# A change to a kernel

A Trainium2 kernel in Tile. Each change is traced through the code before it is run; then its result is given, and at the end why.

## The inputs

From the reference program:

~~~python
D_MODEL = 1024
BATCH = 1
SEQ = 1024
DEPTH = 1
DEC_BATCH = 8
DEC_SEQ = 8
PAST_LEN = 8192
PAGE_SIZE = 128
EPS = 1e-6
POOL_WINDOWS = (2, 4, 8, 16)
N_POOL_GROUPS = len(POOL_WINDOWS)
D_POOL = D_MODEL // 2
POOL_GROUP = D_POOL // N_POOL_GROUPS
POOL_BUF = max(POOL_WINDOWS) - 1
SSM_EXPAND = 2
D_INNER = SSM_EXPAND * D_MODEL
HEAD_DIM = 64
N_HEADS = D_INNER // HEAD_DIM
N_BC_GROUPS = 4
HEADS_PER_GROUP = N_HEADS // N_BC_GROUPS
D_STATE = 128
CONV_W = 4
D_XBC = D_INNER + 2 * N_BC_GROUPS * D_STATE
CHUNK = 128
N_BRANCH = 2
SPLITS = (D_POOL, 2 * D_POOL, 2 * D_POOL + D_INNER, 2 * D_POOL + D_INNER + D_XBC,
          2 * D_POOL + D_INNER + D_XBC + N_HEADS)
IN_COLS = 2 * D_POOL + D_INNER + D_XBC + N_HEADS + N_BRANCH * D_MODEL
kernel_name = "pool_ssd_gated_hybrid_step"
_drawn_inputs = setup_inputs
def setup_inputs(seed: int = 0) -> dict:
    key = jax.random.key(seed)
    ks = jax.random.split(key, 24)
    nrm = lambda k, shape, s: jax.random.normal(k, shape, jnp.float32) * s
    dt0 = jnp.exp(jax.random.uniform(ks[13], (DEPTH, N_HEADS), jnp.float32, np.log(1e-3), np.log(1e-1)))
    return {
        "x_prompt": nrm(ks[0], (BATCH, SEQ, D_MODEL), 1.0),
        "x_sample": nrm(ks[1], (DEC_BATCH, DEC_SEQ, D_MODEL), 1.0),
        "state_pool": nrm(ks[2], (DEPTH, DEC_BATCH, POOL_BUF, D_POOL), 1.0),
        "state_conv": nrm(ks[3], (DEPTH, DEC_BATCH, CONV_W - 1, D_XBC), 1.0),
        "state_ssm": nrm(ks[4], (DEPTH, DEC_BATCH, N_HEADS, HEAD_DIM, D_STATE), 0.5),
        "c_prompt": nrm(ks[5], (BATCH, D_MODEL), 1.0),
        "c_sample": nrm(ks[6], (DEC_BATCH, D_MODEL), 1.0),
        "w_ada": nrm(ks[7], (DEPTH, D_MODEL, 3 * D_MODEL), 0.5 * D_MODEL ** -0.5),
        "b_ada": nrm(ks[8], (DEPTH, 3 * D_MODEL), 0.02),
        "norm_g": 1.0 + nrm(ks[9], (DEPTH, D_MODEL), 0.05),
        "w_in": nrm(ks[10], (DEPTH, D_MODEL, IN_COLS), D_MODEL ** -0.5),
        "conv_w": nrm(ks[11], (DEPTH, CONV_W, D_XBC), CONV_W ** -0.5),
        "conv_b": nrm(ks[12], (DEPTH, D_XBC), 0.02),
        "dt_bias": dt0 + jnp.log(-jnp.expm1(-dt0)),
        "a_log": jnp.log(jax.random.uniform(ks[14], (DEPTH, N_HEADS), jnp.float32, 1.0, 16.0)),
        "d_skip": 1.0 + nrm(ks[15], (DEPTH, N_HEADS), 0.1),
        "ssm_norm_g": 1.0 + nrm(ks[16], (DEPTH, D_INNER), 0.05),
        "pool_w": nrm(ks[17], (DEPTH, N_POOL_GROUPS, POOL_GROUP, POOL_GROUP), POOL_GROUP ** -0.5),
        "pool_scale": 1.0 + nrm(ks[18], (DEPTH, D_POOL), 0.1),
        "w_pool_out": nrm(ks[19], (DEPTH, D_POOL, D_MODEL), D_POOL ** -0.5),
        "w_ssm_out": nrm(ks[20], (DEPTH, D_INNER, D_MODEL), D_INNER ** -0.5),
        "w_o": nrm(ks[21], (DEPTH, D_MODEL, D_MODEL), D_MODEL ** -0.5),
        "final_g": 1.0 + nrm(ks[22], (D_MODEL,), 0.05),
    }
def setup_inputs(seed=0):
    import zlib
    import numpy as np
    out = dict(_drawn_inputs(seed))
    spreads = {}
    factors = {'d_skip': 8.0, 'ssm_norm_g': 7.011, 'pool_scale': 5.987}
    for name, (base, spread) in spreads.items():
        noise = np.random.default_rng([zlib.crc32(name.encode()), seed]).standard_normal(out[name].shape)
        drawn = base * np.exp(spread * noise) if base else spread * noise
        out[name] = __import__('jax').numpy.asarray(drawn.astype(out[name].dtype))
    for name, factor in factors.items():
        out[name] = (out[name] * factor).astype(out[name].dtype)
    return out
~~~

## The kernel

This version passes the check below. Parts that the changes do not touch are left out, as marked.

~~~python
from contextlib import ExitStack
import concourse.bass as bass
import concourse.tile as tile
from concourse import mybir
from concourse.masks import make_identity
from concourse._compat import with_exitstack
F32 = mybir.dt.float32
F32R = mybir.dt.float32r
AF = mybir.ActivationFunctionType
ALU = mybir.AluOpType
PSUM = bass.MemoryType.PSUM
DRAM = bass.MemoryType.DRAM
PRI = 0
PRIO = 2000
PW = (1,)
RAW = 3
# ... lines 17 to 24 left out
P = 128
D = 1024
KT = D // P
SEQ = 1024
NB = 8
NS = 64
T = SEQ + NS
DI = 2048
NH = 32
NG = 4
DP = 512
DX = 3072
CH = 128
NC = SEQ // CH
# ... lines 39 to 42 left out
GB = ((0, 384), (384, 352), (736, 352))
WINS = (2, 4, 8, 16)
HF, SB = T // 2, T // 4
FAR = 1e30
# ... lines 47 to 53 left out
):
    nc = tc.nc
    uid = [0]
    def nm(s):
        uid[0] += 1
        return f"{s}_{uid[0]}"
    cp = ctx.enter_context(tc.tile_pool(name="cp", bufs=1))
    wp = ctx.enter_context(tc.tile_pool(name="wp", bufs=3))
# ... lines 62 to 66 left out
    def open_(name, bufs, side="left"):
# ... lines 68 to 71 left out
        for _ in range(n):
# ... lines 73 to 75 left out
    right = tc.tile_pool(name="tf", bufs=1, side="right", reuse_waits="tile")
    tfp = right.__enter__()
    def H(shape=(P, T), dt=F32R):
        return hp.tile(list(shape), dt, tag="H", name=nm("H"))
    def PB():
        return psB.tile([P, 512], F32, tag="ps", name=nm("ps"))
    def PA():
        return psA.tile([P, 512], F32, tag="mm", name=nm("mm"))
    def const(shape, name, dt=F32):
        return cp.tile(shape, dt, tag=name, name=name)
    load = nc.sync.dma_start
    store_ = nc.scalar.dma_start
    mm = nc.tensor.matmul
    act = nc.scalar.activation
    V = nc.vector
    ident = const([P, P], "ident")
# ... lines 92 to 95 left out
    nc.gpsimd.affine_select(blk, blk, [[8, NB]], ALU.is_ge, 0.0, base=7, channel_multiplier=-1)
# ... lines 97 to 124 left out
    def split(raw, ncols=P):
        hi = wp.tile([P, 4, P], F32R, tag="whi", name=nm("whi"), bufs=4)
        lo = wp.tile([P, 4, P], F32R, tag="wlo", name=nm("wlo"), bufs=4)
# ... lines 128 to 130 left out
    def raw_(shape=(P, 4, P)):
        return wp.tile(list(shape), F32, tag="raw", name=nm("raw"), bufs=RAW)
    def prep(src, nk, gain=None):
# ... lines 134 to 164 left out
        px = PB()
# ... lines 166 to 177 left out
        for half in range(2):
# ... lines 179 to 181 left out
    tf = [None] * KT
    def x0_turn(k, after=None):
# ... lines 184 to 186 left out
        tf[k] = tfp.tile([P, T], F32, tag="tf", name=nm("tf"), bufs=8)
# ... lines 188 to 196 left out
        for half in range(2):
# ... lines 198 to 208 left out
    for half in range(2):
# ... lines 210 to 221 left out
    def h_group(g3):
# ... lines 223 to 228 left out
        for k in range(KT):
# ... lines 230 to 235 left out
            hi = hh_[k][:, o:o + w]
# ... lines 237 to 253 left out
                    low(k - LAG)
            else:
                low(k)
        if g3 == 0:
            for k in range(KT - LAG, KT):
# ... lines 259 to 264 stand in the diff
                hi, lo = w[k // 4]
                a, b = hi[:, k % 4, :], lo[:, k % 4, :]
                mm(ps[:, :n], a, rh[k][:, o:o + n], start=(k == 0), stop=False)
                mm(ps[:, :n], a, rl[k][:, o:o + n], start=False, stop=False)
# ... lines 269 to 274 stand in the diff
    def late_loads():
        va = sm.tile([120, P], F32, tag="stc", name="va")
        load(va[0:96, :], conv_w[0].rearrange("k (m p) -> (k m) p", p=P))
        load(va[96:120, :], conv_b[0].rearrange("(m p) -> m p", p=P))
        V.memset(dtb, 0.0)
# ... lines 280 to 289 left out
    def dram(name, shape):
        return dr.tile(list(shape), F32, tag=name, name=name)
    acs_d, E_d, dts_d = dram("acs_d", [NH, T]), dram("E_d", [NH, T]), dram("dts_d", [P, T])
    gs_d = [dram(f"gs{m}", [P, T]) for m in range(8)]
    gp_d = [dram(f"gp{m}", [P, T]) for m in range(8)]
    m1_d = [dram(f"m1{m}", [P, T]) for m in range(8)]
# ... lines 296 to 301 stand in the diff
        return lambda k, s: (hh_[4 * j + k][:, sl(s)], hl_[4 * j + k][:, sl(s)])
    def s_part(lst):
        return lambda k, s: (lst[k][:, 0, SB * s:SB * s + SB], lst[k][:, 1, SB * s:SB * s + SB])
    def combine():
        L_, R_ = slice(0, HF), slice(HF, T)
# ... lines 307 to 309 left out
        def part(lst, k, src, gps=False):
            lst[k] = hp.tile([P, 2, HF], F32R, tag="H", name=nm("S"))
            parts(src, lst[k][:, 0], lst[k][:, 1], gps)
        for k in range(4):
            a, b = tf[k], tf[k + 4]
            V.tensor_tensor(b[:, R_], a[:, R_], b[:, R_], ALU.add)
            V.tensor_tensor(a[:, R_], a[:, L_], a[:, R_], ALU.subtract)
# ... lines 317 to 323 stand in the diff
            part(S1, k, b[:, R_])
        for k in range(4):
            parts(tf[k + 4][:, L_], hh_[k][:, R_], hl_[k][:, R_], True)
    def pair_w(c0, c1):
        def run():
            with tc.high_priority(PRI):
                raws = []
                for j in range(2):
                    r = pa.tile([P, 4, 2, P], F32, tag="rawA", name=nm("rawA"), bufs=3)
                    rows_ = w_in[0, j * 512:(j + 1) * 512]
                    if c1 == c0 + P:
                        load(r, rows_[:, c0:c0 + 2 * P].rearrange("(k p) (t c) -> p k t c", p=P, c=P))
                    else:
                        for t, c in enumerate((c0, c1)):
                            load(r[:, :, t], rows_[:, c:c + P].rearrange("(k p) c -> p k c", p=P))
                    raws.append(r)
                b11, b12, b21, b22 = raws[0][:, :, 0], raws[0][:, :, 1], raws[1][:, :, 0], raws[1][:, :, 1]
                def diff(eng, x, y):
                    t = raw_()
                    eng.tensor_tensor(t, x, y, ALU.subtract)
                    return t
                w = [split(b11)]
                t1 = diff(V, b12, b11)
                t2 = diff(V, b22, t1)
                w.append(split(t2))
# ... lines 349 to 357 stand in the diff
                mm(p, hi, ah, start=(k == 0), stop=False)
                mm(p, hi, al, start=False, stop=False)
                mm(p, lo, ah, start=False, stop=(k == 3))
            with tc.high_priority(PRI):
                use(s, p)
    def strassen(w, d0, d1):
        def tmp(tag):
            return pa.tile([P, 2, SB], F32, tag=tag, name=nm(tag))
        def add(x, y):
# ... lines 367 to 385 left out
    def pair(c0, c1, f0, f1):
        def run(w):
            its = [f0, f1]
            strassen(w, *[next(it) for it in its])
            for it in its:
                for _ in it:
                    pass
        return (pair_w(c0, c1), run)
    def to_dram(func, dst):
        def done(o, n, comb, buf):
            s = (o % HF) // SB
            comb(buf[:, s])
            act(buf[:, s], buf[:, s], func)
            if s:
                store_(dst[:, o + n - HF:o + n], buf.rearrange("p s n -> p (s n)"))
        yield done
    def dt_w():
        raw = [raw_() for _ in range(2)]
# ... lines 404 to 430 left out
        def done(o, n, comb, buf):
            e = min(o + n, SEQ) - o
            comb(up[:, 15 + o:15 + o + e], 0, e)
            if e < n:
                comb(us[:, :, 15:23], e, n, lambda t: t.rearrange("p (b t) -> p b t", t=8))
# ... lines 436 to 476 left out
    def zp_unit(gi):
        sz = GA([P, T])
        def done(o, n, comb, buf):
            comb(sz[:, o:o + n])
            act(sz[:, o:o + n], sz[:, o:o + n], AF.Silu)
# ... lines 482 to 484 left out
    def first_unit(w):
        tags = iter(("s1", "u2", "u3", "c2", "s1", "u2"))
        def sink(dst):
            def done(o, n, ps):
                buf = pa.tile([P, HF], F32, tag=next(tags), name=nm("g0"))
                act(buf[:, :n], ps[:, :n], AF.Sigmoid)
                store_(dst[:, o:o + n], buf[:, :n])
# ... lines 492 to 498 left out
    CW_ = SEQ + 3 + 11 * NB
    def conv_unit(mc, dst):
        rp = GA([P, CW_ + 8])
# ... lines 502 to 508 left out
        def done(o, n, comb, buf):
            e = min(o + n, SEQ) - o
            comb(rp[:, 3 + o:3 + o + e], 0, e)
            if e < n:
                comb(seg[:, :, 3:11], e, n, lambda t: t.rearrange("p (b t) -> p b t", t=8))
# ... lines 514 to 518 left out
        nc.tensor.transpose(ps[:27, :P], t27, ident)
        o27 = sm.tile([27, P], F32, tag="o27", name=nm("o27"))
        act(o27, ps[:27, :P], AF.Copy)
        store_(new_conv_p[0, 0, :, mc * P:(mc + 1) * P], o27[0:3])
# ... lines 523 to 529 stand in the diff
        s64 = sm.tile([P, NB, 8], F32, tag="rsm", name=nm("s64"))
        act(d[:, :SEQ], d[:, :SEQ], AF.Silu)
        act(s64, d[:, SEQ + 3:CW_].rearrange("p (b t) -> p b t", t=11)[:, :, 0:8], AF.Silu)
        store_(dst[:, :SEQ], d[:, :SEQ])
        store_(dst[:, SEQ:], s64.rearrange("p b t -> p (b t)"))
    def dt_end():
        nc.gpsimd.memset(mask, 1.0)
        nc.gpsimd.affine_select(mask, mask, [[1, P]], ALU.is_ge, 0.0, base=0, channel_multiplier=-1)
        nc.gpsimd.memset(maskS, 1.0)
        nc.gpsimd.affine_select(maskS, maskS, [[8, NB], [1, 8]], ALU.is_ge, 0.0, base=0, channel_multiplier=-1)
# ... lines 540 to 543 left out
        F = 9 * NH
        s0 = sp.tile([P, 8 * P], F32, tag="dec", name="s0", bufs=2)
        s1 = sp.tile([P, NS], F32, tag="bt", name="s1", bufs=2)
        load(s0, dts_d[:, :SEQ])
        load(s1, dts_d[:, SEQ:])
        def tmp(tag, bufs):
            return sp.tile([P, 512], F32, tag=tag, name=nm(tag), bufs=bufs)[:, :F]
        x = tmp("xd", 2)
        for c0 in (0, 4, 8):
# ... lines 553 to 555 left out
            cs = range(c0, min(c0 + 4, 9))
            for c in cs:
                n = P if c < 8 else NS
                nc.tensor.transpose(ps[:n, (c - c0) * P:(c - c0 + 1) * P], s0[:, c * P:c * P + n] if c < 8 else s1, ident)
# ... lines 560 to 566 stand in the diff
        V.tensor_scalar(q, e, 2.0, None, ALU.add)
        V.reciprocal(q, q)
        V.tensor_tensor(e, e, q, ALU.mult)
        V.tensor_tensor(s2, e, e, ALU.mult)
# ... lines 571 to 586 left out
        pt = PB()
        mm(pt[:, :256], ones, a[:, :256], start=True, stop=True)
        mm(pt[:NS, 256:F], blkS, a[:NS, 256:F], start=True, stop=True)
        ac = acT.rearrange("p c h -> p (c h)")
        wd = wdT.rearrange("p c h -> p (c h)")
        for n, f in ((P, slice(0, 256)), (NS, slice(256, F))):
# ... lines 593 to 603 stand in the diff
        V.tensor_copy(wd3.rearrange("p a h -> p (a h)"), ps[:96, :2 * NH])
        act(Elb.rearrange("p c h -> p (c h)"), pt[:, :256], AF.Exp, scale=-1.0)
        for c0 in range(0, 9, 4):
            cs = range(c0, min(c0 + 4, 9))
            n = sum(P if c < 8 else NS for c in cs)
            ps = PB()
            for c in cs:
                m = P if c < 8 else NS
                nc.tensor.transpose(ps[:NH, (c - c0) * P:(c - c0) * P + m], acT[:m, c, :], ident[:m, :m])
# ... lines 613 to 621 stand in the diff
        m = 4 * g + 2 * i
        return pair(cc(m), cc(m + 1), conv_unit(m, xbc_d[g][:, 2 * i]), conv_unit(m + 1, xbc_d[g][:, 2 * i + 1]))
    def bcpair(g):
        return pair(cc(16 + g), cc(20 + g), conv_unit(16 + g, xbc_d[g][:, 4]), conv_unit(20 + g, xbc_d[g][:, 5]))
# ... lines 626 to 631 left out
    gpairs += [gpair(C_G + D + m * P, AF.Sigmoid, gs_d[m:m + 2]) for m in range(2, 8, 2)]
    light = zpairs + gpairs
    heavy = [upair(3)]
    for g in range(NG):
# ... lines 636 to 642 stand in the diff
        nxt = 0
        done_w = 0
        for i, (pf, run) in enumerate(units):
            if pf is not None:
                while nxt < len(widx) and nxt <= done_w + ahead:
                    pend[widx[nxt]] = units[widx[nxt]][0]()
                    nxt += 1
                done_w += 1
                run(pend.pop(i))
            else:
                run(None)
    def plain(f):
        return (None, lambda w: f())
    def weave(main, side):
        out, j = [], 0
        for i, u in enumerate(main):
            out.append(u)
            e = (i + 1) * len(side) // len(main)
            out += side[j:e]
            j = e
        return out
    def to_conv():
        nonlocal right
        right.__exit__(None, None, None)
        right = tc.tile_pool(name="ga", bufs=1, side="right", reuse_waits="tile")
        gas.append(right.__enter__())
    def to_ssd():
        nonlocal right, sp, mask, maskS, blkS, dtT, acT, wdT, wd3, blk3, Elb
        right.__exit__(None, None, None)
        right = tc.tile_pool(name="sp", bufs=2, side="right", reuse_waits="tile")
        sp = right.__enter__()
        def one(shape, name):
            return sp.tile(shape, F32, tag=name, name=name, bufs=1)
        mask, maskS, blkS = one([P, P], "mask"), one([NS, NB, 8], "maskS"), one([NS, NS], "blkS")
        dtT, acT, wdT = one([P, 9, NH], "dtT"), one([P, 9, NH], "acT"), one([P, 9, NH], "wdT")
        wd3, blk3, Elb = one([96, 2, NH], "wd3"), one([96, 4], "blk3"), one([P, NC, NH], "Elb")
        with tc.high_priority(PRIO):
            dt_end()
    sp = mask = maskS = blkS = dtT = acT = wdT = wd3 = blk3 = Elb = None
    h_group(0)
    x_norm(1)
    x_norm(2)
# ... lines 685 to 692 stand in the diff
    yp4 = open_("yp4", 4)
    ck = open_("ck", 1)
    def G(shape=(P, T), dt=F32):
        return gp.tile(list(shape), dt, tag="G", name=nm("G"))
    def R(shape=(P, T), dt=F32):
        return gp.tile(list(shape), dt, tag="R", name=nm("R"), bufs=2)
    def Y4(dt=F32R):
        return yp4.tile([P, 4, T], dt, tag="Y", name=nm("Y"))
    sq_acc = gp.tile([P, T], F32, tag="sq", name="sq_acc", bufs=1)
    acc = [None] * 8
    yh, yl = [None] * NG, [None] * NG
# ... lines 704 to 707 left out
    def gate_w(i):
        half, kk = divmod(i, 2)
        out = []
        for r in range(4):
            tag = ("raw", "raw", "whi", "wlo")[r]
            raw = wp.tile([P, 512], F32, tag=tag, name=nm("gw"), bufs=RAW if r < 2 else 4)
# ... lines 714 to 717 left out
    def gate_part(i):
        half, kk = divmod(i, 2)
        def run(w):
            if kk == 0:
                pg[0] = PB()
            for r in range(4):
                mm(pg[0][32 * r:32 * r + 32, :], scT[:, 4 * kk + r, :], w[r], start=(kk == 0), stop=(kk == 1))
            if kk:
                if half == 0:
                    g4.append(G([P, D]))
# ... lines 728 to 733 stand in the diff
        load(bg, b_ada[0, 2 * D:3 * D].partition_broadcast(NB + 1))
        for r in range(4):
            store_(gate_r[r], g4[0][32 * r:32 * r + NB + 1, :])
            gr = G([NB + 1, D])
# ... lines 738 to 740 left out
    def p_split():
        ph, pl = Y4(), Y4()
        for gi in range(4):
            y = R()
            load(y, yp_d[gi])
            act(ph[:, gi], y, AF.Copy)
            V.tensor_tensor(pl[:, gi], y, ph[:, gi].bitcast(F32), ALU.subtract)
        ph_.extend(ph[:, gi] for gi in range(4))
        pl_.extend(pl[:, gi] for gi in range(4))
    ph_, pl_ = [], []
    def P_unit(m):
        def run(w):
            sg = R()
# ... lines 754 to 926 stand in the diff
            acc[m] = G()
            def done(o, n, ps, a=acc[m]):
                act(a[:, o:o + n], ps[:, :n], AF.Copy)
        else:
# ... lines 931 to 951 stand in the diff
    def M(shape=(P, T), dt=F32):
        return mp.tile(list(shape), dt, tag="m", name=nm("m"))
    rstd = sq_acc
    for o, n in BLK:
# ... lines 956 to 964 left out
    def wo_prep(k, mem):
        if k < 4:
            hi, lo = w4[0][:, k, :D], w4[1][:, k, :D]
        else:
            hi, lo = mem((P, D), F32R), mem((P, D), F32R)
        for half in range(2):
            c = slice(half * 512, half * 512 + 512)
# ... lines 972 to 978 stand in the diff
        act(sh[:, 0:NS], acc[k][:, SEQ:], AF.Copy)
        V.tensor_tensor(sh[:, NS:P], acc[k][:, SEQ:], sh[:, 0:NS].bitcast(F32), ALU.subtract)
        def sample_mm():
            for part in wo[k]:
# ... lines 983 to 986 left out
        hi, lo = mem((P, SEQ), F32R), mem((P, SEQ), F32R)
# ... lines 988 to 991 left out
    def m_done(m):
        r = R()
        load(r, gs_d[m])
        nc.gpsimd.tensor_tensor(r, r, rstd, ALU.mult)
        mt = M()
        load(mt, m1_d[m])
        a = acc[m]
# ... lines 999 to 1011 stand in the diff
                m_split(m, M if m < 4 else G)
            if m < 6:
                with tc.high_priority(PRIO):
                    samples[m]()
        return (pf, run)
    run_units([tail_unit(m) for m in range(8)])
    y4 = [Y4(), Y4()]
    slots = [y[:, q] for y in y4 for q in range(4)]
    def late(shape, dt=F32R):
# ... lines 1021 to 1027 left out
        return wp.tile([P, 512], F32, tag=tag, name=nm("half"), bufs=4)
# ... lines 1029 to 1036 left out
    for half in range(2):
# ... lines 1038 to 1047 left out
        for half in range(2):
# ... lines 1049 to 1053 left out
        for half in range(2):
# ... lines 1055 to 1057 left out
        act(xs_, gsm, AF.Square, accum_out=sso[:, 8:9])
# ... lines 1059 to 1064 left out
        for half in range(2):
            store_(ysr[:, half * 512:half * 512 + 512], gsm[64 * half:64 * half + 64])
    sample = sample_rows()
    for i in range(8):
# ... lines 1069 to 1076 left out
            q, s3 = gp.tile([P, T], F32, tag="sq", name="q", bufs=1)[:, :D], const([P, 4], "s3")
        rl = sso[:, i:i + 1]
# ... lines 1079 to 1116 left out
def kernel(**inputs):
# ... lines 1118 to 1122 left out
    for name in _INS:
        a = _np.ascontiguousarray(inputs[name])
        arrays[f"in_{name}"] = a
        args.append(nc.dram_tensor(f"in_{name}", a.shape, mybir.dt.from_np(a.dtype), kind="ExternalInput").ap())
    for i, (shape, dtype) in enumerate(_OUTS):
        dt = mybir.dt.from_np(_np.dtype(dtype))
        args.append(nc.dram_tensor(f"out_{i}", shape, dt, kind="ExternalOutput").ap())
# ... lines 1130 to 1133 left out
~~~

## The check

Each version is built for the chip and then run in the instruction-level simulator with its race detector on. The run must end, and the outputs must be finite and agree with the reference within bounds. A version can fail by a data race, a semaphore race, a deadlock, NaN or inf, wrong values, a read of memory that it has not written, or a refusal by the build. The simulator fills memory that was never written with NaN and refuses most reads of bytes that still belong to an earlier tile. Tile gives a tile its slot at its first write; tiles of one tag take their slots in the order in which the code first writes them, while other ready work may be reordered; a deadlock over slots is found when the kernel is built.

## Change 1, to the kernel above

~~~diff
--- before.py
+++ after.py
@@ -259,6 +259,9 @@
                 hl_[k] = H()
                 low(k)
     def gemm(w, rh, rl, nk, done, blocks=GB):
+        for _ in gemm_(w, rh, rl, nk, done, blocks):
+            pass
+    def gemm_(w, rh, rl, nk, done, blocks=GB):
         for o, n in blocks:
             ps = PA()
             for k in range(nk):
@@ -269,6 +272,7 @@
                 mm(ps[:, :n], b, rh[k][:, o:o + n], start=False, stop=(k == nk - 1))
             with tc.high_priority(PRI):
                 done(o, n, ps)
+            yield
     dtb = const([P, 2], "dtb")
     Dv = const([P, 16], "Dv")
     cvT = pa.tile([P, 120], F32, tag="cvT", name="cvT")
@@ -296,6 +300,7 @@
     yp_d = [dram(f"yp{m}", [P, T]) for m in range(4)]
     z_d = [dram(f"z{g}", [P, 4, T]) for g in range(NG)]
     xbc_d = [dram(f"xbc{g}", [P, 6, T]) for g in range(NG)]
+    ys_d = [dram(f"ys{g}", [P, 4, NS]) for g in range(NG)]
     S2, S1, S3 = [None] * 4, [None] * 4, [None] * 4
     def a_part(i, j):
         sl = lambda s: slice(HF * i + SB * s, HF * i + SB * s + SB)
@@ -317,7 +322,7 @@
             V.tensor_tensor(a[:, L_], b[:, R_], a[:, L_], ALU.subtract)
             part(S2, k, a[:, L_])
         for k in range(4):
-            part(S3, k, tf[k][:, R_], True)
+            part(S3, k, tf[k][:, R_])
         for k in range(4):
             a, b = tf[k], tf[k + 4]
             V.tensor_tensor(b[:, L_], b[:, L_], a[:, L_], ALU.subtract)
@@ -349,9 +354,11 @@
                 w += [split(diff(nc.gpsimd, b22, b12)), split(t1), split(b21), split(diff(nc.gpsimd, t2, b21)), split(b22)]
             return w
         return run
+    turn = [0]
     def product(w, A, use):
         for s in range(2):
-            p = PA()[:, :SB]
+            turn[0] ^= 1
+            p = (PA if turn[0] else PB)()[:, :SB]
             for k in range(4):
                 hi, lo = w[0][:, k], w[1][:, k]
                 ah, al = A(k, s)
@@ -523,7 +530,7 @@
         store_(new_conv_s[0, :, :, mc * P:(mc + 1) * P], o27[3:27])
         n = CW_ - 3
         d = GA([P, CW_])
-        V.tensor_scalar(d[:, :n], rp[:, 0:n], cvT[:, mc:mc + 1], cvT[:, 96 + mc:97 + mc], ALU.mult, ALU.add)
+        act(d[:, :n], rp[:, 0:n], AF.Identity, scale=cvT[:, mc:mc + 1], bias=cvT[:, 96 + mc:97 + mc])
         for k in range(1, 4):
             V.scalar_tensor_tensor(d[:, :n], rp[:, k:k + n], cvT[:, 24 * k + mc:24 * k + mc + 1], d[:, :n],
                                    ALU.mult, ALU.add)
@@ -560,7 +567,7 @@
             V.tensor_reduce(x[:, c0 * NH:(c0 + len(cs)) * NH].rearrange("p (c h) -> p c h", h=NH),
                             ps[:, :len(cs) * P].rearrange("p (c r h) -> p c h r", r=4, h=NH),
                             axis=mybir.AxisListType.X, op=ALU.add)
-        r, e, q, s2, p = tmp("xd", 2), tmp("xw", 1), tmp("h0", 2), tmp("h0", 2), tmp("hT", 1)
+        r, e, q, s2, p = tmp("xd", 2), tmp("xw", 1), tmp("h0", 3), tmp("h0", 3), tmp("hT", 1)
         V.tensor_scalar(r, x, 0.0, None, ALU.max)
         act(e, x, AF.Abs)
         e_ins = act(e, e, AF.Exp, scale=-1.0)
@@ -593,11 +600,11 @@
             V.tensor_copy(ac[:n, f], pa_[:n, f])
             V.tensor_tensor(wd[:n, f], pt[:n, f], ac[:n, f], ALU.subtract)
             act(wd[:n, f], wd[:n, f], AF.Exp, scale=-1.0)
+            V.tensor_tensor(wd[:n, f], wd[:n, f], dt[:n, f], ALU.mult)
         sel3 = sp.tile([NS, 2, 3, 32], F32, tag="hst", name="sel3", bufs=2)
         for hf in range(2):
             nc.gpsimd.tensor_copy(sel3[:, hf], ident[:NS, 32 * hf:32 * hf + 32].unsqueeze(1).to_broadcast([NS, 3, 32]))
-        wdt = tmp("yt", 1)[:NS, :NH]
-        V.tensor_tensor(wdt, wdT[:NS, 8, :], dtT[:NS, 8, :], ALU.mult)
+        wdt = wdT[:NS, 8, :]
         ps = PB()
         for hf in range(2):
             mm(ps[:96, hf * NH:(hf + 1) * NH], sel3[:, hf].rearrange("p r i -> p (r i)"), wdt, start=True, stop=True)
@@ -613,9 +620,134 @@
             at = sp.tile([P, 512], F32, tag="xd", name=nm("at"), bufs=2)[:NH]
             V.tensor_copy(at[:, :n], ps[:NH, :n])
             store_(acs_d[:, c0 * P:c0 * P + n], at[:, :n])
-            E = sp.tile([P, 512], F32, tag="h0", name=nm("E"), bufs=2)[:NH]
+            E = sp.tile([P, 512], F32, tag="h0", name=nm("E"), bufs=3)[:NH]
             act(E[:, :n], at[:, :n], AF.Exp, scale=-1.0)
             store_(E_d[:, c0 * P:c0 * P + n], E[:, :n])
+    SSTEPS = 13
+    def decays(dec, g, c):
+        S = P if c < NC else NS
+        load(dec, acs_d[8 * g:8 * g + 8, c * P:c * P + S].partition_broadcast(S))
+        if c < NC:
+            nc.gpsimd.affine_select(dec, dec, [[0, 8], [1, P]], ALU.is_ge, FAR, base=0, channel_multiplier=-1)
+        else:
+            dS = dec.rearrange("p h (b i) -> p h b i", i=8)
+            nc.gpsimd.affine_select(dS, dS, [[0, 8], [8, NB], [1, 8]], ALU.is_ge, FAR, base=0, channel_multiplier=-1)
+            nc.gpsimd.affine_select(dS, dS, [[0, 8], [-8, NB], [0, 8]], ALU.is_ge, FAR, base=0, channel_multiplier=1)
+        for h in range(8):
+            act(dec[:, h], dec[:, h], AF.Exp, bias=acT[:S, c, 8 * g + h:8 * g + h + 1], scale=-1.0)
+    def load_E(E2, g, c):
+        S = P if c < NC else NS
+        for hh in range(2):
+            load(E2[64 * hh:64 * hh + 64],
+                 E_d[8 * g:8 * g + 8, c * P:c * P + S].rearrange("(q h) t -> h q t", h=2)[hh].partition_broadcast(64))
+    def inner(xd, dec, S):
+        pi = PB()
+        for h in range(8):
+            q, hh = divmod(h, 2)
+            mm(pi[64 * hh:64 * hh + 64, q * S:(q + 1) * S], xd[:S, h, :], dec[:S, h], start=True, stop=True)
+        return pi[:, :4 * S].rearrange("p (q i) -> p q i", i=S)
+    def spt(shape, tag, bufs, dt=F32):
+        return sp.tile(list(shape), dt, tag=tag, name=nm(tag), bufs=bufs)
+    def ssd_samples(g):
+        S = NS
+        xb = spt([P, 6, NS], "hst", 2)
+        load(xb, xbc_d[g][:, :, SEQ:])
+        Bf, Cf = xb[:, 4], xb[:, 5]
+        E2 = spt([P, 4, NS], "hst", 2)
+        load_E(E2, g, NC)
+        dec = spt([P, 8, P], "dec", 2)[:NS, :, :NS]
+        decays(dec, g, NC)
+        h0s = {}
+        def h0_load(j):
+            hf, q = divmod(j, 4)
+            h0 = spt([P, 4, P], "h0", 3)
+            load(h0, state_ssm[0, 4 * hf:4 * hf + 4, 8 * g + 2 * q:8 * g + 2 * q + 2].rearrange("b h p n -> (h p) b n"))
+            h0s[j] = h0
+        h0_load(0)
+        yield
+        px = PB()
+        for q in range(4):
+            nc.tensor.transpose(px[:S, q * P:(q + 1) * P], xb[:, q], ident)
+        pc = PB()
+        mm(pc[:S, :S], Bf, Cf, start=True, stop=True)
+        xd = spt([P, 8, 64], "xd", 2)
+        V.tensor_tensor(xd[:S], px[:S].rearrange("p (h d) -> p h d", d=64),
+                        dtT[:S, NC, 8 * g:8 * g + 8].unsqueeze(2).to_broadcast([S, 8, 64]), ALU.mult)
+        V.tensor_tensor(dec, dec, pc[:S, :S].unsqueeze(1).to_broadcast([S, 8, S]), ALU.mult)
+        h0_load(1)
+        yield
+        t = spt([P, 4, P], "xd", 2)[:, :, :NS]
+        for q in range(4):
+            act(t[:, q], xb[:, q], AF.Copy, scale=Dv[:, 4 * g + q:4 * g + q + 1])
+        V.tensor_tensor(t, inner(xd, dec, S), t, ALU.add)
+        for hf in range(2):
+            rep = spt([P, 5, 2, 3, 16], "yt", 1).rearrange("p q a r i -> p q (a r i)").rearrange(
+                "p q (r i) -> p q r i", i=32)
+            nc.gpsimd.tensor_copy(rep, xb[:, 0:5, 32 * hf:32 * hf + 32].unsqueeze(2).to_broadcast([P, 5, 3, 32]))
+            px = PB()
+            for q in range(4):
+                nc.tensor.transpose(px[:96, q * P:(q + 1) * P], rep[:, q].rearrange("p r i -> p (r i)"), ident)
+            pb = PB()
+            nc.tensor.transpose(pb[:96, :P], rep[:, 4].rearrange("p r i -> p (r i)"), ident)
+            xs = spt([P, 8, 64], "xw", 1)
+            V.tensor_tensor(xs[:96], px[:96].rearrange("p (h d) -> p h d", d=64),
+                            wd3[:, hf, 8 * g:8 * g + 8].unsqueeze(2).to_broadcast([96, 8, 64]), ALU.mult)
+            xh = spt([P, 512], "dec", 2, F32R)
+            xsf = xs.rearrange("p h d -> p (h d)")
+            act(xh[:96], xsf[:96], AF.Copy)
+            V.tensor_tensor(xh[64:96], xsf[64:96], xh[64:96].bitcast(F32), ALU.subtract)
+            bx = spt([P, P], "bt", 2, F32R)
+            act(bx[:96], pb[:96, :P], AF.Copy)
+            V.tensor_tensor(bx[32:64], pb[32:64, :P], bx[32:64].bitcast(F32), ALU.subtract)
+            Bb = spt([P, 4, P], "dec", 2, F32R)
+            V.tensor_tensor(Bb[:96], bx[:96].bitcast(F32).unsqueeze(1).to_broadcast([96, 4, P]),
+                            blk3.unsqueeze(2).to_broadcast([96, 4, P]), ALU.mult)
+            cz = spt([P, 4, 32], "cz", 2)
+            V.memset(cz, 0.0)
+            V.tensor_copy(cz[:, :, 0:8], Cf[:, 32 * hf:32 * hf + 32].rearrange("p (b i) -> p b i", i=8))
+            po = None
+            hts = {}
+            for q in range(5):
+                if q < 4:
+                    j = 4 * hf + q
+                    if j + 2 < 8:
+                        h0_load(j + 2)
+                    pt = PB()
+                    for b in range(4):
+                        nc.tensor.transpose(pt[:, b * P:(b + 1) * P], h0s[j][:, b, :], ident)
+                    hts[q] = spt([P, 512], ("hT", "yt")[q % 2], 1)
+                    act(hts[q], pt, AF.Copy)
+                if q > 0:
+                    r = q - 1
+                    h0 = h0s.pop(4 * hf + r)
+                    if po is None:
+                        po = PB()
+                    for b in range(4):
+                        mm(po[32 * b:32 * b + 32, r * P:(r + 1) * P], cz[:, b, :], hts[r][:, b * P:(b + 1) * P],
+                           start=True, stop=True)
+                    pu = PB()
+                    mm(pu, xh[:96, r * P:(r + 1) * P], Bb[:96].rearrange("p b n -> p (b n)"), start=True, stop=True)
+                    for b in range(4):
+                        cc_ = 32 * hf + 8 * b + 7
+                        V.scalar_tensor_tensor(h0[:, b, :], h0[:, b, :], E2[:, r, cc_:cc_ + 1],
+                                               pu[:, b * P:(b + 1) * P], ALU.mult, ALU.add)
+                    store_(new_ssm_s[0, 4 * hf:4 * hf + 4, 8 * g + 2 * r:8 * g + 2 * r + 2]
+                           .rearrange("b h p n -> (h p) b n"), h0)
+                if q < 4:
+                    yield
+            yo = spt([P, 512], "hT", 1)
+            act(yo, po, AF.Copy)
+            pn = PB()
+            for q in range(4):
+                nc.tensor.transpose(pn[:, q * P:(q + 1) * P], yo[:, q * P:(q + 1) * P], ident)
+            tn = spt([P, 4, P], "yt", 1)[:, :, :32]
+            V.tensor_tensor(tn.rearrange("p q (b i) -> p q b i", i=8),
+                            pn.rearrange("p (q b i) -> p q b i", q=4, i=32)[:, :, :, 0:8],
+                            E2[:, :, 32 * hf:32 * hf + 32].rearrange("p q (b i) -> p q b i", i=8), ALU.mult)
+            th = t[:, :, 32 * hf:32 * hf + 32]
+            V.tensor_tensor(th, th, tn, ALU.add)
+            yield
+        store_(ys_d[g], t)
     def cc(m):
         return C_X + m * P
     def xpair(g, i):
@@ -636,7 +768,7 @@
         heavy += [xpair(g, 0), xpair(g, 1), bcpair(g)]
         if g < 3:
             heavy.append(upair(2 - g))
-    LAST = 3
+    LAST = 6
     def run_units(units, ahead=1):
         pend = {}
         widx = [i for i, u in enumerate(units) if u[0] is not None]
@@ -685,8 +817,9 @@
     units = [(lambda: w_first, first_unit), plain(late_loads), (dt_w, dt_unit), plain(combine), plain(to_conv), light[0]]
     units.append(plain(lambda: load(new_pool_s[0, :, 0:7, :], state_pool[0, :, 8:15, :])))
     units += weave(heavy, light[1:-LAST])
-    units.append(plain(to_ssd))
-    units += light[-LAST:]
+    units += [plain(to_ssd), light[-LAST]]
+    units += weave(light[1 - LAST:], [plain(lambda it=it: next(it, None)) for it in
+                                      [it for g in range(NG) for it in [ssd_samples(g)] * SSTEPS]])
     run_units(units)
     close(2)
     gp = open_("gp", 8)
@@ -728,6 +861,7 @@
                 act(g4[0][:, half * 512:half * 512 + 512], pg[0], AF.Copy)
                 if half:
                     gate_end()
+            yield
         return (lambda: gate_w(i), run)
     def gate_end():
         bg = G([NB + 1, D])
@@ -754,173 +888,99 @@
             load(sg, gp_d[m])
             def done(o, n, ps):
                 V.tensor_tensor(sg[:, o:o + n], ps[:, :n], sg[:, o:o + n], ALU.mult)
-            gemm(w, ph_, pl_, 4, done)
+            yield from gemm_(w, ph_, pl_, 4, done)
             store_(m1_d[m], sg)
         return (lambda: prep(w_pool_out[0, :, m * P:(m + 1) * P], 4), run)
     hst = [None] * NG
-    def ckt(shape, tag, bufs=1, dt=F32):
-        return ck.tile(list(shape), dt, tag=tag, name=nm(tag), bufs=bufs)
-    def ssd_chunk(g, c):
-        S = P if c < NC else NS
+    def ckt(shape, tag, bufs=2):
+        return ck.tile(list(shape), F32, tag=tag, name=nm(tag), bufs=bufs)
+    def finish(g, o, S, v, sz):
+        V.tensor_tensor(v, v, sz, ALU.mult)
+        act(sz, v, AF.Square)
+        nc.gpsimd.tensor_tensor(sz[:, 0:2], sz[:, 0:2], sz[:, 2:4], ALU.add)
+        sa = sq_acc[:, o:o + S]
+        if g == 0:
+            nc.gpsimd.tensor_tensor(sa, sz[:, 0], sz[:, 1], ALU.add)
+        else:
+            nc.gpsimd.tensor_tensor(sz[:, 0], sz[:, 0], sz[:, 1], ALU.add)
+            nc.gpsimd.tensor_tensor(sa, sa, sz[:, 0], ALU.add)
+        yhc = yh[g][:, :, o:o + S]
+        act(yhc, v, AF.Copy)
+        nc.gpsimd.tensor_tensor(yl[g][:, :, o:o + S], v, yhc.bitcast(F32), ALU.subtract)
+    def sample_end(g):
+        sz = ckt([P, 4, P], "sz")[:, :, :NS]
+        load(sz, z_d[g][:, :, SEQ:])
+        v = ckt([P, 4, P], "v")[:, :, :NS]
+        load(v, ys_d[g])
+        finish(g, SEQ, NS, v, sz)
+    def chunk(g, c):
         o = c * P
-        xb = ckt([P, 6, P], "xb", 2)
-        load(xb[:, :, :S], xbc_d[g][:, :, o:o + S])
-        Bf, Cf = xb[:, 4, :S], xb[:, 5, :S]
-        dec = sp.tile([P, 8, P], F32, tag="dec", name=nm("dec"))
-        load(dec[:S, :, :S], acs_d[8 * g:8 * g + 8, o:o + S].partition_broadcast(S))
-        if c < NC:
-            nc.gpsimd.affine_select(dec, dec, [[0, 8], [1, P]], ALU.is_ge, FAR, base=0, channel_multiplier=-1)
-        else:
-            dS = dec[:S, :, :S].rearrange("p h (b i) -> p h b i", i=8)
-            nc.gpsimd.affine_select(dS, dS, [[0, 8], [8, NB], [1, 8]], ALU.is_ge, FAR, base=0, channel_multiplier=-1)
-            nc.gpsimd.affine_select(dS, dS, [[0, 8], [-8, NB], [0, 8]], ALU.is_ge, FAR, base=0, channel_multiplier=1)
+        xb = ckt([P, 6, P], "xb")
+        load(xb, xbc_d[g][:, :, o:o + P])
+        Bf, Cf = xb[:, 4], xb[:, 5]
+        dec = spt([P, 8, P], "dec", 2)
+        decays(dec, g, c)
         if c > 0:
-            E2 = ckt([P, 4, P], "E2", 2)
-            for hh in range(2):
-                load(E2[64 * hh:64 * hh + 64, :, :S],
-                     E_d[8 * g:8 * g + 8, o:o + S].rearrange("(q h) t -> h q t", h=2)[hh].partition_broadcast(64))
-        sz = ckt([P, 4, P], "sz", 2)
-        load(sz[:, :, :S], z_d[g][:, :, o:o + S])
+            E2 = ckt([P, 4, P], "E2")
+            load_E(E2, g, c)
+        sz = ckt([P, 4, P], "sz")
+        load(sz, z_d[g][:, :, o:o + P])
+        yield
         px = PB()
         for q in range(4):
-            nc.tensor.transpose(px[:S, q * P:(q + 1) * P], xb[:, q, :S], ident)
-        pxv = px[:S].rearrange("p (h d) -> p h d", d=64)
-        xd = sp.tile([P, 8, 64], F32, tag="xd", name=nm("xd"))
-        V.tensor_tensor(xd[:S], pxv, dtT[:S, c, 8 * g:8 * g + 8].unsqueeze(2).to_broadcast([S, 8, 64]), ALU.mult)
+            nc.tensor.transpose(px[:, q * P:(q + 1) * P], xb[:, q], ident)
+        pbc = PB()
+        nc.tensor.transpose(pbc[:, :P], Bf, ident)
+        mm(pbc[:, P:2 * P], Bf, Cf, start=True, stop=True)
+        pxv = px.rearrange("p (h d) -> p h d", d=64)
+        heads = slice(8 * g, 8 * g + 8)
+        xd = spt([P, 8, 64], "xd", 2)
+        V.tensor_tensor(xd, pxv, dtT[:, c, heads].unsqueeze(2).to_broadcast([P, 8, 64]), ALU.mult)
+        xw = spt([P, 8, 64], "xw", 1)
+        V.tensor_tensor(xw, pxv, wdT[:, c, heads].unsqueeze(2).to_broadcast([P, 8, 64]), ALU.mult)
+        V.tensor_tensor(dec, dec, pbc[:, P:2 * P].unsqueeze(1).to_broadcast([P, 8, P]), ALU.mult)
+        bt = spt([P, P], "bt", 2)
+        act(bt, pbc[:, :P], AF.Copy)
         xD = ckt([P, 4, P], "xD")
         for q in range(4):
-            act(xD[:, q, :S], xb[:, q, :S], AF.Copy, scale=Dv[:, 4 * g + q:4 * g + q + 1])
-        if c < NC:
-            xw = sp.tile([P, 8, 64], F32, tag="xw", name=nm("xw"), bufs=1)
-            nc.gpsimd.tensor_tensor(xw, xd, wdT[:, c, 8 * g:8 * g + 8].unsqueeze(2).to_broadcast([P, 8, 64]), ALU.mult)
-            pb = PB()
-            nc.tensor.transpose(pb[:S, :P], Bf, ident)
-            bt = sp.tile([P, P], F32, tag="bt", name=nm("bt"), bufs=2)
-            act(bt, pb[:, :P], AF.Copy)
-        pc = PB()
-        mm(pc[:S, :S], Bf, Cf, start=True, stop=True)
-        for h in range(8):
-            act(dec[:S, h, :S], dec[:S, h, :S], AF.Exp, bias=acT[:S, c, 8 * g + h:8 * g + h + 1], scale=-1.0)
-        V.tensor_tensor(dec[:S, :, :S], dec[:S, :, :S], pc[:S, :S].unsqueeze(1).to_broadcast([S, 8, S]), ALU.mult)
-        pi = PB()
-        for h in range(8):
-            q, hh = divmod(h, 2)
-            mm(pi[64 * hh:64 * hh + 64, q * S:(q + 1) * S], xd[:S, h, :], dec[:S, h, :S], start=True, stop=True)
-        if c == NC:
-            t = sp.tile([P, 4, P], F32, tag="xd", name=nm("yt"))
-            rep = R([P, 5, 2, 3, 32])
-            for q in range(5):
-                nc.gpsimd.tensor_copy(rep[:, q], xb[:, q, :S].rearrange("p (a i) -> p a i", i=32)
-                                      .unsqueeze(2).to_broadcast([P, 2, 3, 32]))
-            for hf in range(2):
-                px = PB()
-                for q in range(4):
-                    nc.tensor.transpose(px[:96, q * P:(q + 1) * P], rep[:, q, hf].rearrange("p a i -> p (a i)"), ident)
-                pb = PB()
-                nc.tensor.transpose(pb[:96, :P], rep[:, 4, hf].rearrange("p a i -> p (a i)"), ident)
-                xs = sp.tile([P, 8, 64], F32, tag="xw", name=nm("xs"), bufs=1)
-                V.tensor_tensor(xs[:96], px[:96].rearrange("p (h d) -> p h d", d=64),
-                                wd3[:, hf, 8 * g:8 * g + 8].unsqueeze(2).to_broadcast([96, 8, 64]), ALU.mult)
-                xh = sp.tile([P, 512], F32R, tag="yt", name=nm("xh"), bufs=1)
-                xsf = xs.rearrange("p h d -> p (h d)")
-                act(xh[:96], xsf[:96], AF.Copy)
-                V.tensor_tensor(xh[64:96], xsf[64:96], xh[64:96].bitcast(F32), ALU.subtract)
-                bx = sp.tile([P, P], F32R, tag="bt", name=nm("bx"), bufs=2)
-                act(bx[:96], pb[:96, :P], AF.Copy)
-                V.tensor_tensor(bx[32:64], pb[32:64, :P], bx[32:64].bitcast(F32), ALU.subtract)
-                Bb = sp.tile([P, 4, P], F32R, tag="dec", name=nm("Bb"))
-                V.tensor_tensor(Bb[:96], bx[:96].bitcast(F32).unsqueeze(1).to_broadcast([96, 4, P]),
-                                blk3.unsqueeze(2).to_broadcast([96, 4, P]), ALU.mult)
-                cz = ckt([P, 4, 32], "cz", 2)
-                V.memset(cz, 0.0)
-                V.tensor_copy(cz[:, :, 0:8], Cf[:, 32 * hf:32 * hf + 32].rearrange("p (b i) -> p b i", i=8))
-                for q in range(4):
-                    if q % 2 == 0:
-                        yield
-                    if q == 0:
-                        po = PB()
-                    h0 = sp.tile([P, 4, P], F32, tag="h0", name=nm("h0"), bufs=2)
-                    sl = (slice(4 * hf, 4 * hf + 4), slice(8 * g + 2 * q, 8 * g + 2 * q + 2))
-                    load(h0, state_ssm[0, sl[0], sl[1]].rearrange("b h p n -> (h p) b n"))
-                    pt = PB()
-                    for b in range(4):
-                        nc.tensor.transpose(pt[:, b * P:(b + 1) * P], h0[:, b, :], ident)
-                    hT = sp.tile([P, 512], F32, tag="hT", name=nm("hT"), bufs=1)
-                    act(hT, pt, AF.Copy)
-                    for b in range(4):
-                        mm(po[32 * b:32 * b + 32, q * P:(q + 1) * P], cz[:, b, :], hT[:, b * P:(b + 1) * P],
-                           start=True, stop=True)
-                    pu = PB()
-                    mm(pu, xh[:96, q * P:(q + 1) * P], Bb[:96].rearrange("p b n -> p (b n)"), start=True, stop=True)
-                    for b in range(4):
-                        cc_ = 32 * hf + 8 * b + 7
-                        V.scalar_tensor_tensor(h0[:, b, :], h0[:, b, :], E2[:, q, cc_:cc_ + 1],
-                                               pu[:, b * P:(b + 1) * P], ALU.mult, ALU.add)
-                    store_(new_ssm_s[0, sl[0], sl[1]].rearrange("b h p n -> (h p) b n"), h0)
-                yo = sp.tile([P, 512], F32, tag="hT", name=nm("yo"), bufs=1)
-                act(yo, po, AF.Copy)
-                pn = PB()
-                for q in range(4):
-                    nc.tensor.transpose(pn[:, q * P:(q + 1) * P], yo[:, q * P:(q + 1) * P], ident)
-                for q in range(4):
-                    cs = slice(32 * hf, 32 * hf + 32)
-                    V.tensor_tensor(t[:, q, cs].rearrange("p (b i) -> p b i", i=8),
-                                    pn[:, q * P:(q + 1) * P].rearrange("p (b i) -> p b i", i=32)[:, :, 0:8],
-                                    E2[:, q, cs].rearrange("p (b i) -> p b i", i=8), ALU.mult)
-        elif c > 0:
+            act(xD[:, q], xb[:, q], AF.Copy, scale=Dv[:, 4 * g + q:4 * g + q + 1])
+        yield
+        if c == 0:
+            yh[g], yl[g] = Y4(), Y4()
+        pu = PB()
+        mm(pu, bt, xw.rearrange("p h d -> p (h d)"), start=True, stop=True)
+        if c > 0:
             pn = PB()
             for q in range(4):
-                mm(pn[:, q * S:(q + 1) * S], hst[g][:, q * P:(q + 1) * P], Cf, start=True, stop=True)
-            t = sp.tile([P, 4, P], F32, tag="yt", name=nm("yt"), bufs=1)
-            V.tensor_tensor(t, pn.rearrange("p (q i) -> p q i", i=S), E2, ALU.mult)
-        v = ckt([P, 4, P], "v", 2)[:, :, :S]
+                mm(pn[:, q * P:(q + 1) * P], hst[g][:, q * P:(q + 1) * P], Cf, start=True, stop=True)
+        pi = inner(xd, dec, P)
+        hn = spt([P, 512], "hst", 2)
+        if c == 0:
+            act(hn, pu, AF.Copy)
+        else:
+            nc.gpsimd.tensor_tensor(hn.rearrange("p (h d) -> p h d", d=64), hst[g].rearrange("p (h d) -> p h d", d=64),
+                                    Elb[:, c, heads].unsqueeze(2).to_broadcast([P, 8, 64]), ALU.mult)
+            V.tensor_tensor(hn, hn, pu, ALU.add)
+        hst[g] = hn
+        v = ckt([P, 4, P], "v")
         if c > 0:
-            V.tensor_tensor(t[:, :, :S], t[:, :, :S], xD[:, :, :S], ALU.add)
-        V.tensor_tensor(v, pi[:, :4 * S].rearrange("p (q i) -> p q i", i=S), (t if c > 0 else xD)[:, :, :S], ALU.add)
-        V.tensor_tensor(v, v, sz[:, :, :S], ALU.mult)
-        sq = sz[:, :, :S]
-        act(sq, v, AF.Square)
-        nc.gpsimd.tensor_tensor(sq[:, 0:2], sq[:, 0:2], sq[:, 2:4], ALU.add)
-        sa = sq_acc[:, o:o + S]
-        if g == 0:
-            nc.gpsimd.tensor_tensor(sa, sq[:, 0], sq[:, 1], ALU.add)
-        else:
-            nc.gpsimd.tensor_tensor(sq[:, 0], sq[:, 0], sq[:, 1], ALU.add)
-            nc.gpsimd.tensor_tensor(sa, sa, sq[:, 0], ALU.add)
-        yhc = yh[g][:, :, o:o + S]
-        act(yhc, v, AF.Copy)
-        V.tensor_tensor(yl[g][:, :, o:o + S], v, yhc.bitcast(F32), ALU.subtract)
-        if c < NC:
-            pu = PB()
-            mm(pu, bt, xw.rearrange("p h d -> p (h d)"), start=True, stop=True)
-            hn = sp.tile([P, 512], F32, tag="hst", name=nm("hst"))
-            if c == 0:
-                act(hn, pu, AF.Copy)
-            else:
-                nc.gpsimd.tensor_tensor(hn.rearrange("p (h d) -> p h d", d=64), hst[g].rearrange("p (h d) -> p h d", d=64),
-                                Elb[:, c, 8 * g:8 * g + 8].unsqueeze(2).to_broadcast([P, 8, 64]), ALU.mult)
-                V.tensor_tensor(hn, hn, pu, ALU.add)
-            hst[g] = hn
-            if c == NC - 1:
-                pt = PB()
-                for q in range(4):
-                    nc.tensor.transpose(pt[:, q * P:(q + 1) * P], hn[:, q * P:(q + 1) * P], ident)
-                fo = sp.tile([P, 4, P], F32, tag="h0", name=nm("fo"), bufs=2)
-                act(fo, pt.rearrange("p (q n) -> p q n", n=P), AF.Copy)
-                store_(new_ssm_p[0, 0, 8 * g:8 * g + 8].rearrange("(q h) p n -> (h p) q n", h=2), fo)
-    def ssd_list(g):
-        def start():
-            yh[g], yl[g] = Y4(), Y4()
-        l = [plain(start)]
-        for c in (0, 1, 2, 3, 8, 4, 5, 6, 7):
-            it = ssd_chunk(g, c)
-            l += [plain(lambda it=it: next(it, None))] * (5 if c == NC else 1)
-        return l
+            t = spt([P, 4, P], "yt", 1)
+            V.tensor_tensor(t, pn.rearrange("p (q i) -> p q i", i=P), E2, ALU.mult)
+            V.tensor_tensor(xD, xD, t, ALU.add)
+        V.tensor_tensor(v, pi, xD, ALU.add)
+        finish(g, o, P, v, sz)
+        if c == NC - 1:
+            pt = PB()
+            for q in range(4):
+                nc.tensor.transpose(pt[:, q * P:(q + 1) * P], hn[:, q * P:(q + 1) * P], ident)
+            fo = spt([P, 4, P], "h0", 3)
+            act(fo, pt.rearrange("p (q n) -> p q n", n=P), AF.Copy)
+            store_(new_ssm_p[0, 0, 8 * g:8 * g + 8].rearrange("(q h) p n -> (h p) q n", h=2), fo)
     def S_unit(g, m, done):
         def run(w):
             rh = [yh[g][:, q] for q in range(4)]
             rl = [yl[g][:, q] for q in range(4)]
-            gemm(w, rh, rl, 4, done(m))
+            yield from gemm_(w, rh, rl, 4, done(m))
         return (lambda: prep(w_ssm_out[0, g * 512:(g + 1) * 512, m * P:(m + 1) * P], 4, vT[:, 24 + 4 * g:28 + 4 * g]), run)
     def s_done(m):
         if acc[m] is None:
@@ -931,21 +991,51 @@
             def done(o, n, ps, a=acc[m]):
                 V.tensor_tensor(a[:, o:o + n], ps[:, :n], a[:, o:o + n], ALU.add)
         return done
-    HOLD = 2
-    main = []
+    prods = []
     for m in range(8):
-        main.append(P_unit(m))
+        prods.append(P_unit(m))
         if m % 2:
-            main.append(gate_part(m // 2))
-    units = [plain(p_split)]
-    held = []
-    for g in range(NG):
-        k = len(main) - HOLD
-        units += held + weave(main[:k], ssd_list(g))
-        held = main[k:]
-        main = [S_unit(g, m, s_done) for m in range(8)]
-    units += held
-    run_units(units)
+            prods.append(gate_part(m // 2))
+    for g in range(NG - 1):
+        prods += [S_unit(g, m, s_done) for m in range(8)]
+    made = 0
+    left = iter(())
+    def pieces():
+        ws = {}
+        nxt = 0
+        for i, (pf, run) in enumerate(prods):
+            while nxt < len(prods) and nxt <= i + 1:
+                ws[nxt] = prods[nxt][0]()
+                nxt += 1
+            yield from run(ws.pop(i))
+    pc_ = pieces()
+    HOLD = 2.0
+    steps = [(0, 0), (8 + HOLD, 28), (16 + HOLD, 52), (24 + HOLD, 76), (32 + HOLD, 100)]
+    def products(t):
+        nonlocal made
+        for (t0, n0), (t1, n1) in zip(steps, steps[1:]):
+            if t0 <= t <= t1:
+                due = n0 + (n1 - n0) * (t - t0) / (t1 - t0)
+        while made < due:
+            next(pc_, None)
+            made += 1
+    p_split()
+    seq = [chunk(g, c) for g in range(NG) for c in range(NC)]
+    next(seq[0])
+    next(seq[1])
+    next(seq[0])
+    for i in range(len(seq)):
+        next(seq[i], None)
+        if i % NC == 3:
+            sample_end(i // NC)
+        if i + 2 < len(seq):
+            next(seq[i + 2])
+        products(i + 0.4)
+        if i + 1 < len(seq):
+            next(seq[i + 1])
+        products(i + 1.0)
+    for _ in pc_:
+        pass
     close(1)
     right.__exit__(None, None, None)
     mp = ctx.enter_context(tc.tile_pool(name="mp", bufs=14, side="right", reuse_waits="tile"))
@@ -972,7 +1062,7 @@
             raw = raw_([P, 512])
             load(raw, w_o[0, k * P:(k + 1) * P, c])
             act(hi[:, c], raw, AF.Copy)
-            (nc.gpsimd if half in PW else V).tensor_tensor(lo[:, c], raw, hi[:, c].bitcast(F32), ALU.subtract)
+            nc.gpsimd.tensor_tensor(lo[:, c], raw, hi[:, c].bitcast(F32), ALU.subtract)
         wo[k] = (hi, lo)
     def m_split(k, mem):
         sh = sm.tile([P, P], F32R, tag="stc", name=nm("sh"))
@@ -999,13 +1089,18 @@
         def done(o, n, ps):
             s = slice(o, o + n)
             V.tensor_tensor(a[:, s], ps[:, :n], a[:, s], ALU.add)
+            if m < 7:
+                s = slice(0, T)
+                if o + n < T:
+                    return
             V.tensor_tensor(a[:, s], a[:, s], r[:, s], ALU.mult)
             V.tensor_tensor(a[:, s], a[:, s], mt[:, s], ALU.add)
         return done
     def tail_unit(m):
         pf, run_ = S_unit(3, m, m_done)
         def run(w):
-            run_(w)
+            for _ in run_(w):
+                pass
             if m < 6:
                 wo_prep(m, M)
             if m < 7:
~~~

### Trace

**1. Hunks in order.**
- `gemm` becomes a wrapper over the generator `gemm_`, with one `yield` per block of `GB`.
- New DRAM tiles `ys_d`, four of `[P, 4, NS]`.
- `part(S3, ...)` leaves GpSimd.
- `product` alternates `PA` and `PB`.
- `conv_unit`: the first tap moves to ACT `Identity`.
- `dt_end`: tag `h0` goes from 2 to 3 bufs; `wd` is multiplied by `dt`; `wdt` becomes a view.
- New `decays`, `load_E`, `inner`, `spt`, `ssd_samples` on tags `hst, dec, h0, xd, yt, xw, bt, hT, cz`.
- `LAST` 3 to 6; samples are woven among the last light units.
- `gate_part`, `P_unit`, `S_unit` become generators.
- `finish`, `sample_end`, `chunk` replace `ssd_chunk`; `xD` gets 2 bufs, `cz` moves to `sp`.
- A new driver with `steps`, `pieces`, `products`.
- `wo_prep` subtracts on GpSimd; `m_done` does the last two operations once over T for m < 7.

**2. Generators.** Does any caller drop a generator unrun? `gemm` drains `gemm_`. `P_unit`, `S_unit`, `gate_part` enter `prods`, consumed by `yield from run(ws.pop(i))`; `tail_unit` loops `for _ in run_(w)`. Each `yield` in `gemm_` lies outside the `with tc.high_priority` block. Closed.

**3. `product`.** `p` is 272 fp32, 1088 B, inside one bank. The four k steps finish before `use`, and start is set at k = 0. `PB` is a `[P, 512]` F32 tile, so the shape fits. The consumer does not wait for any later `ps` tile in the printed lines. No cycle.

**4. ACT and GpSimd moves.** `act(d, rp, Identity, scale=[P,1], bias=[P,1])` computes scale*in + bias, the same affine; the Trainium skill's ScalarE page allows per-partition pointers for both and lists identity as a filler in every table set. GpSimd operands in `finish` and `wo_prep` (`v`, `yhc`, `raw`, `hi`) are SBUF tiles, so the PSUM ban is not met.

**5. `wd` times `dt`.** Is the factor counted twice? The old `xw` was `xd * wdT`, with `xd` already holding dt. The new one is `pxv * wdT`, without dt, so the product is equal. The old sample path multiplied `wdT[:NS, 8]` by `dtT`; the new `wdt` reads the slice that `slice(256, F)` with n = NS has just written. The definition of `dt` is in omitted lines 571 to 586; the verdict cannot rest on it.

**6. Sample generator count.** Yields: one after `h0_load(0)`, one after `h0_load(1)`, then per half four at q = 0..3 and one at its end: 2 + 2*5 = 12. The thirteenth `next` performs the store, so `SSTEPS = 13` fits. `weave` over five main units ends with e = 52, all side steps.

**7. Slots in samples.** `hst`: `xb` and `E2` fill both, `xb` to the second half's setup and `E2` to its last `tn`; the next g waits for them only. `xd`: `xd`, then `t`; two slots. `dec`: `dec`, `xh`, `Bb`; `Bb` takes `dec`'s slot after `inner` and the mask product, both earlier. The second half's `xh` waits for the first half's q = 4 matmul, issued before.
- `hT` order: hts0, hts2, yo. hts0 is last read at q = 1, hts2 at q = 3. 
- `yt` order: rep, hts1, hts3, tn. rep is read by transposes before q = 0; hts1 at q = 2; hts3 at q = 4, before tn.
- `h0`: at q = 1 of half 0, `h0_load(3)` is written in the code while tiles 0, 1, 2 hold three slots, and tile 0's store comes later in that trip. Does it deadlock? Tile 0's remaining work needs `po`, `pu`, hts0, `cz`, `E2`, none fed by tile 3. That work is ready and may pass the load, whose slot comes with tile 0's store. At q = 2, tile 4 waits for tile 1 likewise; at half 1, q = 1, j + 2 = 7 is the last.

**8. Sample values and shapes.** `rep` is 5*96 = 480 fp32, below the 512 of `yt`; all 96 columns are written as 3*32. The transposes read `[P, 96]`. `po` gets four 32-row blocks for each of four q, so `act(yo, po)` reads written bytes. `t` holds D*x plus the intra part, then each half adds its 32 columns of `tn`; all 64 are covered. `tn`, `pn`, `E2` views are `[P, 4, 4, 8]`: three free dims, within the three-dim patterns for tensor_tensor. Only one input is in PSUM. `ys_d` is stored whole.

**9. Inputs after `to_ssd`.** `xbc_d` is written by conv units, all in `heavy`, before `to_ssd`. Could one of the last six light units use the closed `ga` pool? Three of them are the printed `gs_d` gpairs; the others are in omitted lines 626 to 631, so this stays unproved, though `light = zpairs + gpairs` places gpairs last.

**10. `chunk` pipeline.** Initial: chunk 0 phases 1, 2, chunk 1 phase 1. Trip i: phase 3 of i, phase 1 of i+2, phase 2 of i+1. At i = 0: dec0 dies in `inner`, dec2 takes its slot, dec1 is live: two. `xb`, `E2`, `sz` follow the same pattern; `xw` with one buf is read by `pu` in phase 3 of i before phase 2 of i+1 writes it. `hst[g]` is set by chunk c-1's phase 3, one trip earlier. At i = 3, `sample_end(0)` takes `sz` and `v` between chunk 3 and chunk 5's loads; `yh[0]` exists from i = 0. At i = 31 both guards skip.

**11. `pbc` bank.** A transpose and a start matmul share one bank, columns 0..127 and 128..255. Does the start spoil anything? The Trainium skill's PSUM page says `first_mm` clears bits, not data, and nothing accumulates afterwards. V reads one half and ACT the other; Tile serializes a same-bank pair of two engines within a tensor, so no collision.

**12. `products`.** P blocks 8*3 plus four gates make 28 pieces; each S group adds 24: 52, 76, 100. `steps` equals these. At t = 10 due is 28; at t = 10.4 it is 29.2, so `S_unit(0, 0)` first runs at i = 10, after chunk 7 (i = 7) and `sample_end(0)` (i = 3). All 1088 columns are written. Group 2 starts after t = 26, past i = 23. At t = 32 due is 94; the final loop drains the rest, so the last `acc` writes of `prods` occur.

**13. `Y` slots.** ph, pl, yh0, yl0 fill four. `yh[1]` is first written at i = 8, but at t = 8 only 23 of 28 pieces are issued, so P6 and P7 still read ph and pl. Circular? Those matmuls need `PA`, `R` and weight tiles, none fed by `yh[1]`. v8 and v9 can be held, which blocks v10 at i = 10; all P pieces are issued by the end of i = 9, and gate 3 writes a `pg` tile taken at gate 2. So P finishes and ph, pl are released. `yh[2]` at i = 16 and `yh[3]` at i = 24 repeat this with pieces 52 and 76, due at t = 18 and 26. No cycle.

**14. `sq_acc` and `m_done`.** For g = 0 the eight chunks and `sample_end(0)` write all of 0..1087; later groups add. In `m_done`, blocks end at 384, 736, 1088; for m < 7 only the last gets past the return under `o + n < T`, then one pass over T runs after all three adds. Correct.

**15. Space.** During chunks, `ck` gains one `xD` (2048 B) and loses `cz` (1024 B); `sp` gains one `h0` (2048 B) and `cz` (1024 B): 4096 B in all. The total cannot be formed, since sizes in `sm`, `wp` and `cp` are partly omitted.

**16. Weighing.** No fault follows from the printed lines. The riskiest accesses are the fourth live `h0` and the early first write of `yh[1]`; the former closes on `store_(new_ssm_s...)` not depending on the load, the latter on the P matmuls not depending on `yh[1]`. Remaining doubt: the unformed space sum and the omitted light units. The forecast is a pass.

Verdict before the run: it passes the check (chance of passing: 79 in 100).

### Result

The version passed the check.

## Why change 1 passed

A near version produced NaN or inf:

~~~text
NonfiniteError: ys0_384 has 32768 nan elements, 100%
~~~

From that version to this one:

~~~diff
--- before.py
+++ after.py
@@ -624,5 +624,5 @@
             act(E[:, :n], at[:, :n], AF.Exp, scale=-1.0)
             store_(E_d[:, c0 * P:c0 * P + n], E[:, :n])
-    SSTEPS = 12
+    SSTEPS = 13
     def decays(dec, g, c):
         S = P if c < NC else NS
~~~

The place where the near version broke is the count of resumptions for `ssd_samples`. The code holds two yields before the halves. Each half then yields four times under `if q < 4:` and once after `V.tensor_tensor(th, th, tn, ALU.add)`. That is 2 + 2*5 = 12. The only write of the result, `store_(ys_d[g], t)`, stands after the twelfth yield, so it needs a thirteenth `next`. `SSTEPS = 13` gives it, and `[ssd_samples(g)] * SSTEPS` puts 52 side steps into the weave, whose last slice ends at 5 * 52 // 5 = 52.

The near version differs only in `SSTEPS = 12`. Every sum into `t` is still issued, but each generator stops at its last yield and the store is never built. A generator left suspended at a yield raises nothing, so the build does not show it. The message names `ys0_384` with 32768 NaN elements, 100%, which equals 128 * 4 * 64, the whole of the first `ys_d` tile. The access that met it is likely `load(v, ys_d[g])` in `sample_end`; the message does not name the instruction. The rule comes from the code and the check: memory never written holds NaN.

The trace in hindsight. The forecast was right. Step 6 decided it: it counted 12 yields and found that "The thirteenth `next` performs the store", which is exactly what the near version loses. Step 8's "`ys_d` is stored whole" and step 10's placing of `sample_end(0)` at i = 3 complete the path to the reader.



Steps 5, 9 and 15 rested on left-out lines. The pass settles for this build and simulator that the `dt` factor gives values within bounds, that the last six light units do not break on the closed `ga` pool, and that the extra 4096 B fit. It also settles the slot questions of steps 7 and 13: no deadlock was found over the fourth `h0` tile or `yh[1]`. None of this was run on a chip.

To carry over. When a unit becomes a generator advanced a fixed number of times with `next(it, None)`, count its yields and check that the number of calls is at least one more, because code after the last yield, here the only store to `ys_d`, is otherwise silently never issued.
